# A change to a kernel

A Trainium2 kernel in raw Bass. Each change is traced through the code before it is run; then its result is given, and at the end why.

## The inputs

From the reference program:

~~~python
D_MODEL = 1024
BATCH = 1
SEQ = 256
DEPTH = 1
MEM_LEN = 256
D_RNN = D_MODEL
LRU_HEADS = 16
LRU_HEAD_DIM = D_RNN // LRU_HEADS
LRU_CONV = 4
LRU_C = 8.0
D_CONV = D_MODEL
CONF_KERNEL = 31
N_BRANCH = 2
D_IN = 2 * D_RNN + 2 * D_CONV + N_BRANCH * D_MODEL
XA_HEADS = 4
XA_HEAD_DIM = D_MODEL // XA_HEADS
N_EXPERTS = 32
TOP_K = 4
D_EXPERT = D_MODEL
SWIGLU_ALPHA = 1.702
SWIGLU_LIMIT = 7.0
MOE_BLOCK = 256
NORM_EPS = 1e-5
kernel_name = "hybrid_rglru_conformer_xattn_moe_encoder"
~~~

The reference program's inputs, by name, type and shape:

~~~text
x: float32 [1, 256, 1024]
mem: float32 [1, 256, 1024]
norm_mix_g: float32 [1, 1024]
w_in: float32 [1, 1024, 6144]
b_branch_gate: float32 [1, 2, 1024]
lru_conv_w: float32 [1, 4, 1024]
lru_conv_b: float32 [1, 1024]
lru_w_a: float32 [1, 2, 16, 64, 64]
lru_b_a: float32 [1, 2, 1024]
lru_w_i: float32 [1, 2, 16, 64, 64]
lru_b_i: float32 [1, 2, 1024]
lru_lambda: float32 [1, 2, 1024]
w_rnn_out: float32 [1, 1024, 1024]
conf_dw_w: float32 [1, 31, 1024]
conf_dw_b: float32 [1, 1024]
conf_ln_g: float32 [1, 1024]
conf_ln_b: float32 [1, 1024]
w_conf_out: float32 [1, 1024, 1024]
w_out: float32 [1, 1024, 1024]
norm_xa_g: float32 [1, 1024]
norm_mem_g: float32 [1, 1024]
xa_w_q: float32 [1, 1024, 1024]
xa_w_kv: float32 [1, 1024, 2048]
xa_w_o: float32 [1, 1024, 1024]
norm_ffn_g: float32 [1, 1024]
router_w: float32 [1, 1024, 32]
router_b: float32 [1, 32]
exp_w_up: float32 [1, 32, 1024, 2048]
exp_b_up: float32 [1, 32, 2048]
exp_w_down: float32 [1, 32, 1024, 1024]
exp_b_down: float32 [1, 32, 1024]
final_norm_g: float32 [1024]
~~~

## The kernel

This version passes the check below. Parts that the changes do not touch are left out, as marked.

~~~python
from contextlib import ExitStack
# ... lines 2 to 7 stand in the diff
ACT = mybir.ActivationFunctionType
AX = mybir.AxisListType
P = 128
D = 1024
KT = D // P
T = 256
TT = T // P
HEADS = 4
HD = D // HEADS
# ... lines 17 to 20 left out
SWIGLU_ALPHA, LIMIT = 1.702, 7.0
LRU_TAPS, CONF_TAPS = 4, 31
# ... lines 23 to 29 stand in the diff
CAP = 64
MAX_ROUNDS = T // CAP
JOBS_MAX = NE * MAX_ROUNDS
POS_W = NE * (MAX_ROUNDS + 1)
NBANK = 4
(P_MIX_G, P_LRU_CB, P_BA, P_BI, P_LAM, P_DW_B, P_LN_G, P_LN_B, P_XA_G, P_MEM_G, P_FFN_G, P_GATE_B,
# ... lines 36 to 47 stand in the diff
    + [("q", i) for i in range(4)]
    + [("score", h) for h in range(HEADS)]
    + [("probT", 0), ("probT", 1), ("attn", 0), ("probT", 2), ("attn", 1), ("probT", 3), ("attn", 2), ("attn", 3)]
    + [("o", i) for i in range(4)] + [("sum_xf", 0), ("gfin", 0), ("gfin", 1), ("logitT", 0), ("logit", 0)]
    + [("htok", i) for i in range(4)] + [("rank", 0), ("gateT", 0)]
)
# ... lines 54 to 59 stand in the diff
               "ga": (w_in, 4 * D), "gb": (w_in, 5 * D), "k": (w_kv, 0), "v": (w_kv, D),
               "ya": (w_rnn_out, 0), "yb": (w_conf_out, 0), "wo": (w_out, 0), "q": (w_q, 0),
               "o": (w_o, 0)}
    with ExitStack() as ctx:
        def sb(name, shape, dt=F32):
# ... lines 65 to 78 stand in the diff
        glu = act_tile("glu", T + CONF_TAPS - 1)
        cv = act_tile("cv")
# ... lines 81 to 86 stand in the diff
        lru_h = act_tile("lru_h")
        gate_a, gate_b = glu[:, :, 0:T], xr[:, :, 0:T]
# ... lines 89 to 95 stand in the diff
        ghot = sig[:, 1, T:2 * T].rearrange("p (t n e) -> p t n e", t=TT, n=TOP)
        par = sb("par", [P, KT, N_PAR])
        ident = sb("ident", [P, P])
        ones = sb("ones", [P, P])
        before = sb("before", [P, P])
        stat = sb("stat", [P, T])
        mstat = sb("mstat", [P, T])
        lam = sb("lam", [P, 7, KT, 2])
# ... lines 104 to 141 left out
        y_ps = ctx.enter_context(nc.psum_tensor("y_ps", [P, TT, D], F32))
        x_in, mem_in, par_in, lruw_in, router_in, gfin_in = map(sem, (
# ... lines 144 to 149 stand in the diff
        logitT_ready = sem("logitT_ready")
        x_sq, m_sq, ln_sq, x1_sq, xf_sq = map(sem, ("x_sq", "m_sq", "ln_sq", "x1_sq", "xf_sq"))
        var_ready, root_ready = sem("var_ready"), sem("root_ready")
        lam_abs, lam_exp, lam_ready = sem("lam_abs"), sem("lam_exp"), sem("lam_ready")
        h_ready, mem_ready = sem("h_ready"), sem("mem_ready")
        sig_ready, glu_ready, xr_ready, gl_ready, k_ready, v_ready = map(sem, (
            "sig_ready", "glu_ready", "xr_ready", "gl_ready", "k_ready", "v_ready"))
        conv_ready, xc_ready, centred, ln_ready, swish_ready = map(sem, (
            "conv_ready", "xc_ready", "centred", "ln_ready", "swish_ready"))
# ... lines 159 to 166 stand in the diff
        chunk_used, bias_in, bias_used = sem("chunk_used"), sem("bias_in"), sem("bias_used")
        pick_ready, wpickT_done, wpickT_ready, gathered, xtok_ready, xgT_done, xg_ready = map(sem, (
            "pick_ready", "wpickT_done", "wpickT_ready", "gathered", "xtok_ready", "xgT_done", "xg_ready"))
        gclip_ready, sigm_ready, act_ready, actT_done, actT_ready = map(sem, (
            "gclip_ready", "sigm_ready", "act_ready", "actT_done", "actT_ready"))
        job_out_ready, y_done, ysum_ready, yvar_ready, yroot_ready, y_ready, stored = map(sem, (
            "job_out_ready", "y_done", "ysum_ready", "yvar_ready", "yroot_ready", "y_ready", "stored"))
        gate_ready = sem("gate_ready")
        v_chain, uclip_ready, ug_ready = sem("v_chain"), sem("uclip_ready"), sem("ug_ready")
        bank_g, bank_u, bank_x, bank_a = bank
        def pair(x):
            return x[:].rearrange("p (m t) -> p m t", m=2)
        def ps(name, i=0):
            return bank[AT[(name, i)] % NBANK]
        def wait_product(eng, name, i=0):
            eng.wait_ge(product, AT[(name, i)] + 1)
# ... lines 183 to 185 left out
        for i in range(4):
            read.update({("cg", i): (sig_ready, i + 1), ("cv", i): (glu_ready, i + 1), ("xr", i): (xr_ready, i + 1),
                         ("gr", i): (gl_ready, i + 1), ("k", i): (k_ready, i + 1), ("v", i): (v_ready, i + 1),
# ... lines 189 to 211 stand in the diff
                    return w_up[e, P * s:P * (s + 1), :].rearrange("a p n -> p (a n)")
                k = 2 * (s - UP_CHUNKS)
                return w_down[e, P * k:P * (k + 2), :].rearrange("a (k p) n -> p (a k) n", p=P)
            def expert_slot(s):
# ... lines 216 to 236 stand in the diff
                first = sp.snap((((r + 3) >> 2) + 1) & 1)
                base = sp.snap(r * NE)
                with sp.Fori(first, NE) as e:
                    job = sp.snap(base + e)
                    sp.wait_ge(bias_used, job)
                    sp.dma_start(bup_row, b_up[bass.ds(e, 1), :]).then_inc(bias_in, 16)
                    for s in range(SLOTS):
                        sp.wait_ge(chunk_used, job * SLOTS + (s + 1))
                        sp.dma_start(expert_slot(s), expert_source(bass.ds(e, 1), s)).then_inc(loaded[s], 16)
# ... lines 246 to 250 left out
        def _(pool):
# ... lines 252 to 259 left out
            pool.iota(iota_i[:], pattern=[[1, P]], base=0, channel_multiplier=0).then_inc(consts, 1)
            pool.memset(glu[:, :, 0:CONF_LEFT], 0.0).then_inc(consts, 1)
# ... lines 262 to 267 stand in the diff
            a.dma_start(par[:], par_d).then_inc(par_in, 16)
            a.dma_start(memT, memT_d).then_inc(mem_in, 16)
            a.wait_ge(zeroed, 1)
            for d in range(2):
                for g, w in enumerate((lru_w_a, lru_w_i)):
                    for odd in range(2):
                        src = w[d].rearrange("(m o) i j -> o i m j", o=2)[odd]
                        a.dma_start(lru_gate_w[64 * odd:64 * odd + 64, 2 * d + g, :, 64 * odd:64 * odd + 64],
                                    src).then_inc(lruw_in, 16)
            a.dma_start(router[:], router_w.rearrange("(k p) e -> p k e", p=P)).then_inc(router_in, 16)
            a.dma_start(rb_row[:], router_b).then_inc(router_in, 16)
            a.dma_start(bd_sb[:], b_down).then_inc(router_in, 16)
# ... lines 280 to 305 stand in the diff
            def copy_v(i):
                wait_product(a, "v", i)
                a.activation(val[:, :, COLS * i:COLS * (i + 1)], pair(ps("v", i)), ACT.Copy).then_inc(v_ready, 1)
            def lru_sigmoids(d):
                for i in range(4):
                    for name, bias, dst in (("ra", P_BA, lru_a), ("ri", P_BI, lru_u)):
                        wait_product(a, f"{name}{d}", i)
                        for m in range(2):
                            a.activation(dst[:, 2 * i + m, :], ps(f"{name}{d}", i)[:, m * T:(m + 1) * T], ACT.Sigmoid,
                                         bias=par[:, 2 * i + m, bias + d:bias + d + 1]).then_inc(lru_gates, 1)
            def lru_coefficients(d):
                a.wait_ge(lru_gates, 16 * (d + 1))
                for m in range(KT):
                    a.activation(lru_t[:, m, :], lru_a[:, m, :], ACT.Tanh, scale=lam[:, 5, m, d:d + 1])
# ... lines 320 to 325 stand in the diff
                                 ACT.Sqrt).then_inc(lru_root, 1)
            def merge_gate(name, col, dst):
                for i in range(4):
                    wait_product(a, name, i)
# ... lines 330 to 354 stand in the diff
                a.activation(lru_a[:, 2 * i:2 * i + 2, :], xT[:, 2 * i:2 * i + 2, :], ACT.Square).then_inc(done, 1)
            for i in range(4):
# ... lines 357 to 365 stand in the diff
                a.wait_ge(smax_ready, h + 1)
                for t in range(TT):
                    a.activation(prob[:, h, t, :], ps("score", h)[:, t * T:(t + 1) * T], ACT.Exp,
                                 bias=sm[:, 1, h, t:t + 1], scale=HD ** -0.5,
                                 accum_out=sm[:, 2, h, t:t + 1]).then_inc(sexp_ready, 1)
            for name, i in (("probT", 0), ("probT", 1), ("attn", 0), ("probT", 2), ("attn", 1), ("probT", 3),
                            ("attn", 2), ("attn", 3)):
                wait_product(a, name, i)
# ... lines 374 to 380 stand in the diff
            for i in range(2):
                wait_product(a, "gfin", i)
                a.activation(gfin[:, 512 * i:512 * (i + 1)], ps("gfin", i)[:], ACT.Copy).then_inc(gfin_ready, 1)
            wait_product(a, "logitT")
            a.activation(lgT, ps("logitT")[:, 0:T], ACT.Copy).then_inc(logitT_ready, 1)
            for i in range(4):
                wait_product(a, "htok", i)
                a.activation(h_tok[:, i // 2, 512 * (i % 2):512 * (i % 2) + 512], ps("htok", i)[:],
                             ACT.Copy).then_inc(htok_ready, 1)
# ... lines 390 to 419 left out
        def _(pe):
            def product_bank(name, i=0):
                n = AT[(name, i)]
                if n >= NBANK:
                    pe.wait_ge(*read[PRODUCTS[n - NBANK]])
                return bank[n % NBANK]
            def sum_channels(name, src, start_wait):
                dst = product_bank(name)
                for s, v in start_wait:
                    pe.wait_ge(s, v)
                for k in range(KT):
                    last = nc.tensor.matmul(dst[:, 0:T], ones[:], src[:, k, :], start=k == 0, stop=k == KT - 1)
                last.then_inc(product, 1)
            def project(name, i, src, token_major=False, arrives=None):
                n = CHUNK_AT[(name, i)]
                dst = product_bank(name, i)
                w = pre_slot[n % PRE_SLOTS]
                pe.wait_ge(pre_loaded[n % PRE_SLOTS], 16 * (n // PRE_SLOTS + 1))
                for m in range(2):
                    for k in range(KT):
                        if arrives and m == 0:
                            pe.wait_ge(*arrives(k))
                        if token_major:
                            lhsT, rhs = src[:, k, m * P:(m + 1) * P], w[:, k, :]
                        else:
# ... lines 445 to 460 stand in the diff
                    for g, name in enumerate((f"ra{d}", f"ri{d}")):
                        dst = product_bank(name, i)
                        for m in range(2):
                            last = nc.tensor.matmul(dst[:, m * T:(m + 1) * T], lru_gate_w[:, 2 * d + g, 2 * i + m, :],
                                                    xc[:, 2 * i + m, :], start=True, stop=True)
                        last.then_inc(product, 1)
# ... lines 467 to 493 stand in the diff
                for t in range(TT):
                    for k in range(2):
                        last = nc.tensor.matmul(dst[:, t * T:(t + 1) * T], qT[:, 2 * h + k, t * P:(t + 1) * P],
                                                keyT[:, 2 * h + k, :], start=k == 0, stop=k == 1)
                last.then_inc(product, 1)
            def transpose_prob(h):
                dst = product_bank("probT", h)
                pe.wait_ge(prob_ready, h + 1)
# ... lines 502 to 506 left out
            def attend(h):
# ... lines 508 to 513 left out
                last.then_inc(product, 1)
            transpose_prob(0)
            for h in range(HEADS):
                if h + 1 < HEADS:
# ... lines 518 to 524 stand in the diff
                    last = nc.tensor.matmul(y_ps[:, t, k * P:(k + 1) * P], xT[:, k, t * P:(t + 1) * P], ident[:],
                                            start=k % 4 == 0, stop=False, skip_group_check=True)
            last.then_inc(chunk_used, SLOTS)
            pe.wait_ge(gfin_in, 16)
            for i in range(2):
                nc.tensor.matmul(product_bank("gfin", i)[:], ones[0:1, :], gfin_row[:, 512 * i:512 * (i + 1)],
                                 start=True, stop=True).then_inc(product, 1)
# ... lines 532 to 585 left out
            with pe.Fori(0, jobs) as j:
# ... lines 587 to 615 left out
                for k in range(KT):
# ... lines 617 to 619 left out
                    for half in range(2):
                        col = D * (k % 2) + 512 * half
# ... lines 622 to 642 left out
        def _(v):
            done = [0]
            def step(ins, lag=0):
                done[0] += 1
                ins.then_inc(v_chain, 1)
                if done[0] > lag:
                    v.wait_ge(v_chain, done[0] - lag)
            def variance(name, buf):
                wait_product(v, name)
                nc.vector.tensor_scalar(buf[:], ps(name)[:, 0:T], 1.0 / D, EPS, ALU.mult, ALU.add).then_inc(var_ready, 1)
# ... lines 653 to 658 stand in the diff
                                                   ALU.mult, ALU.mult).then_inc(ready, 1)
# ... lines 660 to 662 left out
            step(nc.vector.tensor_tensor(iota_c[:], iota_f[:], iota_c[:], ALU.subtract))
            step(nc.vector.tensor_scalar(roff[:], iota_f[:, 0:MAX_ROUNDS + 1], -float(CAP), -1.0, ALU.mult, ALU.add))
# ... lines 665 to 676 stand in the diff
            step(nc.vector.tensor_scalar(lam[:, 2], lam[:, 1], 2.0, None, ALU.add))
            step(nc.vector.reciprocal(lam[:, 2], lam[:, 2]))
# ... lines 679 to 689 left out
            def conv(dst, src, taps, w_col, b_col, m0, ready):
                for tap in range(taps):
                    for m in (m0, m0 + 1):
# ... lines 693 to 697 left out
                        else:
                            ins = nc.vector.scalar_tensor_tensor(dst[:, m, :], x, w, dst[:, m, :], ALU.mult, ALU.add)
                        if tap == taps - 1 and m == m0 + 1:
                            ins.then_inc(ready, 1)
                        else:
                            step(ins, lag=1)
            for i in range(4):
                wait_product(v, "cv", i)
                v.wait_ge(sig_ready, i + 1)
                nc.vector.tensor_tensor(glu[:, 2 * i:2 * i + 2, CONF_LEFT:CONF_LEFT + T], pair(ps("cv", i)),
# ... lines 708 to 713 stand in the diff
            wait_product(v, "ln_mean")
            nc.vector.tensor_scalar(mstat[:], ps("ln_mean")[:, 0:T], 1.0 / D, None, ALU.mult).then_inc(mean_read, 1)
            v.wait_ge(mean_read, 1)
            v.wait_ge(conv_ready, 4)
            spread = lambda s: s[:].rearrange("p (a t) -> p a t", a=1).to_broadcast([P, KT, T])
            nc.vector.tensor_tensor(cv[:], cv[:], spread(mstat), ALU.subtract).then_inc(centred, 1)
            v.wait_ge(xc_ready, 4)
            def lru(d):
                for i in range(4):
                    pr = slice(2 * i, 2 * i + 2)
                    tmp = sig[:, i % 2].rearrange("p (m t) -> p m t", m=2)
# ... lines 725 to 732 left out
                for i in range(4):
                    pr = slice(2 * i, 2 * i + 2)
                    v.wait_ge(lru_root, 4 * d + i + 1)
                    step(nc.vector.tensor_tensor(lru_u[:, pr, :], lru_u[:, pr, :], lru_t[:, pr, :], ALU.mult))
                    for m in (2 * i, 2 * i + 1):
# ... lines 738 to 740 left out
                        nc.vector.tensor_tensor_scan(dst, c, u, 0.0, ALU.mult, ALU.add).then_inc(lru_scanned, 1)
            lru(0)
            variance("ln_var", stat)
# ... lines 744 to 754 stand in the diff
                v.wait_ge(mgate_ready, 10 + 2 * i)
                nc.vector.tensor_tensor(gate_b[:, pr, :], pair(ps("yb", i)), gate_b[:, pr, :], ALU.mult).then_inc(yb_read, 1)
# ... lines 757 to 775 stand in the diff
                nc.vector.tensor_scalar(sm[:, 1, h, :], sm[:, 0, h, :], -HD ** -0.5, None, ALU.mult).then_inc(smax_ready, 1)
            for h in range(HEADS):
                v.wait_ge(sexp_ready, 2 * h + 2)
                step(nc.vector.reciprocal(sm[:, 3, h, :], sm[:, 2, h, :]))
                for t in range(TT):
                    ins = nc.vector.tensor_scalar(prob[:, h, t, :], prob[:, h, t, :], sm[:, 3, h, t:t + 1], None, ALU.mult)
                    if t == 0:
# ... lines 783 to 788 stand in the diff
            rms(hT, xT, stat, P_FFN_G, h_ready)
            wait_product(v, "logit")
            parts = ps("logit")[:, 0:TT * P].rearrange("p (t c e) -> p t e c", t=TT, c=4)
            nc.vector.reduce_sum(lg[:], parts, AX.X).then_inc(logit_read, 1)
# ... lines 793 to 795 left out
            v.wait_ge(v_chain, done[0])
# ... lines 797 to 866 left out
def kernel(**inputs):
# ... lines 868 to 874 left out
    par = np.ascontiguousarray(np.concatenate(rows, axis=0).reshape(N_PAR, KT, P).transpose(2, 1, 0))
# ... lines 876 to 888 left out
~~~

## The check

Each version is built for the chip and then run in the instruction-level simulator with its race detector on. The run must end, and the outputs must be finite and agree with the reference within bounds. A version can fail by a data race, a semaphore race, a deadlock, NaN or inf, wrong values, a read of memory that it has not written, or a refusal by the build. The simulator fills memory that was never written with NaN and refuses most reads of bytes that still belong to an earlier tile. The race detector takes semaphore waits and drains, with what follows from them, as order. Queue order serves between TensorE's matmuls and transposes, except in the row-tile case below; on another engine it does not order a compute instruction's write after an earlier compute instruction's read, whatever the distance. It also counts as data races, when nothing orders them, two engines on one PSUM bank and 32-partition quadrant, reads included; two matmuls from different row tiles of one tiling mode into one bank and quadrant; and two Pool instructions in which different Q7 cores both read or both write the same 16 partitions, the cores being counted from each operand's start partition. A wait on an engine's compute instruction covers its earlier compute instructions. Most reads of SBUF or PSUM bytes last written under another tensor's name are refused, padding included.

## Change 1, to the kernel above

~~~diff
--- before.py
+++ after.py
@@ -2,6 +2,7 @@
 import concourse.bass as bass
 from concourse import mybir
 F32 = mybir.dt.float32
+F32R = mybir.dt.float32r
 I32 = mybir.dt.int32
 U32 = mybir.dt.uint32
 ALU = mybir.AluOpType
@@ -23,7 +24,8 @@
 LRU_LEFT, CONF_LEFT = 2, 15
 CHUNK = 2048
 COLS = CHUNK // KT
-PRE_SLOTS = 4
+PRE_SLOTS = 3
+SPLIT_BUFS = 2
 UP_CHUNKS = KT
 DOWN_CHUNKS = KT // 2
 SLOTS = UP_CHUNKS + DOWN_CHUNKS
@@ -36,12 +38,12 @@
  P_LRU_W, P_DW_W, N_PAR) = (0, 1, 2, 4, 6, 8, 9, 10, 11, 12, 13, 14, 16, 20, 51)
 WEIGHTED = ("cg", "cv", "xr", "gr", "k", "v", "ga", "gb", "ya", "yb", "wo", "q", "o")
 PRODUCTS = (
-    [("sum_x2", 0), ("sum_m2", 0)]
-    + [(n, i) for i in range(4) for n in ("cg", "cv", "xr", "gr")]
-    + [("k", i) for i in range(4)]
+    [("sum_x2", 0)] + [(n, 0) for n in ("cg", "cv", "xr", "gr")] + [("sum_m2", 0)]
+    + [(n, i) for i in range(1, 4) for n in ("cg", "cv", "xr", "gr")]
+    + [("k", i) for i in range(4)] + [("ga", 0)]
     + [("ln_mean", 0)] + [(n, i) for i in range(4) for n in ("ra0", "ri0")]
-    + [("ga", 0), ("ln_var", 0), ("ga", 1), ("ga", 2), ("ga", 3)]
-    + [(n, i) for i in range(4) for n in ("ra1", "ri1")] + [("gb", i) for i in range(4)]
+    + [("ga", 1), ("ln_var", 0), ("ga", 2), ("ga", 3)] + [("gb", i) for i in range(4)]
+    + [(n, i) for i in range(4) for n in ("ra1", "ri1")]
     + [("yb", i) for i in range(4)] + [("ya", i) for i in range(4)]
     + [("v", 0)]
     + [("wo", i) for i in range(4)] + [("v", 1), ("sum_x1", 0), ("v", 2), ("v", 3)]
@@ -54,6 +56,8 @@
 AT = {name: i for i, name in enumerate(PRODUCTS)}
 CHUNKS = [x for x in PRODUCTS if x[0] in WEIGHTED]
 CHUNK_AT = {name: i for i, name in enumerate(CHUNKS)}
+SPLIT = [x for x in CHUNKS if x[0] not in ("k", "v")]
+SPLIT_AT = {name: i for i, name in enumerate(SPLIT)}
 def encoder_kernel(nc, xT_d, memT_d, par_d, w_in, lru_w_a, lru_w_i, w_rnn_out, w_conf_out, w_out,
                    w_q, w_kv, w_o, router_w, router_b, w_up, b_up, w_down, b_down, g_final, out):
     sources = {"xr": (w_in, 0), "gr": (w_in, D), "cv": (w_in, 2 * D), "cg": (w_in, 3 * D),
@@ -65,14 +69,23 @@
             return ctx.enter_context(nc.sbuf_tensor(name, shape, dt))
         def sem(name):
             return ctx.enter_context(nc.semaphore(name))
+        def split_tile(name, shape, over):
+            return nc.alloc_sbuf_tensor_at(name, shape, F32R, offset=over)
+        def next_offset():
+            return -(-nc.sbuf_base // 32) * 32
+        place = {}
+        place["ring"] = next_offset()
         ring = sb("ring", [P, SLOTS, CHUNK])
+        w_hi = split_tile("w_hi", [P, SPLIT_BUFS, KT, COLS], place["ring"])
+        w_lo = split_tile("w_lo", [P, SPLIT_BUFS, KT, COLS], place["ring"] + SPLIT_BUFS * CHUNK * 4)
         lru_gate_w = ring[:, 4:6, :].rearrange("p s (a m n) -> p (s a) m n", m=KT, n=P)
         memT = ring[:, 6, :].rearrange("p (k t) -> p k t", k=KT)
-        lru_t = ring[:, 3, :].rearrange("p (k t) -> p k t", k=KT)
+        lru_t = ring[:, 8, :].rearrange("p (k t) -> p k t", k=KT)
         xc = ring[:, 7, :].rearrange("p (k t) -> p k t", k=KT)
         pre_slot = [ring[:, SLOTS - PRE_SLOTS + i, :].rearrange("p (k n) -> p k n", k=KT)
                     for i in range(PRE_SLOTS)]
         def act_tile(name, width=T):
+            place[name] = next_offset()
             return sb(name, [P, KT, width])
         xT = act_tile("xT")
         hT = act_tile("hT")
@@ -81,6 +94,7 @@
         xr = act_tile("xr", T + LRU_TAPS - 1)
         gl = act_tile("gl")
         keyT = act_tile("keyT")
+        place["val"] = next_offset()
         val = sb("val", [P, TT, D])
         lru_a = act_tile("lru_a")
         lru_u = act_tile("lru_u")
@@ -89,7 +103,12 @@
         qT = lru_a
         prob = lru_u[:, :, :].rearrange("p (h t) m -> p h t m", h=HEADS)
         probT = lru_h[:, :, :].rearrange("p (h t) m -> p h t m", h=HEADS)
-        attnT = gl
+        x_tile = lambda name, over: split_tile(name, [P, KT, T], place[over])
+        x_hi = x_tile("x_hi", "hT")
+        h1_lo, lru_hi, lru_lo = x_tile("h1_lo", "val"), x_tile("lru_hi", "lru_a"), x_tile("lru_lo", "lru_u")
+        mid_lo, attn_lo = x_tile("mid_lo", "lru_h"), x_tile("attn_lo", "gl")
+        h1_parts, swish_parts, lru_parts = (x_hi, h1_lo), (x_hi, h1_lo), (lru_hi, lru_lo)
+        merged_parts, h2_parts, attn_parts = (x_hi, mid_lo), (x_hi, mid_lo), (x_hi, attn_lo)
         sig = sb("sig", [P, 2, 2 * T])
         lgT = sig[:, 0, 0:T]
         hot = sig[:, 1, 0:T].rearrange("p (t n e) -> p t n e", t=TT, n=TOP)
@@ -144,6 +163,12 @@
             "x_in", "mem_in", "par_in", "lruw_in", "router_in", "gfin_in"))
         zeroed, consts = sem("zeroed"), sem("consts")
         pre_loaded = [sem(f"pre_loaded{i}") for i in range(PRE_SLOTS)]
+        w_hi_ready = [sem(f"w_hi_ready{b}") for b in range(SPLIT_BUFS)]
+        w_lo_ready = [sem(f"w_lo_ready{b}") for b in range(SPLIT_BUFS)]
+        h1_hi, h1_done, h2_hi, h2_done, sw_hi, sw_done = map(sem, (
+            "h1_hi", "h1_lo_ready", "h2_hi", "h2_lo_ready", "swish_hi", "swish_lo_ready"))
+        lr_hi, lr_done, mg_hi, mg_done, at_hi, at_done = map(sem, (
+            "lru_hi_ready", "lru_lo_ready", "merged_hi", "merged_lo_ready", "attn_hi", "attn_lo_ready"))
         product = sem("product")
         mean_read, logit_read, rank_read, yb_read, ya_read = map(sem, (
             "mean_read", "logit_read", "rank_read", "yb_read", "ya_read"))
@@ -159,8 +184,8 @@
         lru_gates, lru_exp, lru_sq, lru_root, lru_scanned, lru_ready = map(sem, (
             "lru_gates", "lru_exp", "lru_sq", "lru_root", "lru_scanned", "lru_ready"))
         mgate_ready, merged, x1_ready, xf_ready = map(sem, ("mgate_ready", "merged", "x1_ready", "xf_ready"))
-        q_ready, smax_ready, sexp_ready, prob_ready, probT_ready, attn_ready = map(sem, (
-            "q_ready", "smax_ready", "sexp_ready", "prob_ready", "probT_ready", "attn_ready"))
+        q_ready, smax_ready, sexp_ready, prob_ready, probT_ready = map(sem, (
+            "q_ready", "smax_ready", "sexp_ready", "prob_ready", "probT_ready"))
         top_ready, texp_ready, mask_ready, count_ready, htok_ready, gateT_ready, gfin_ready = map(sem, (
             "top_ready", "texp_ready", "mask_ready", "count_ready", "htok_ready", "gateT_ready", "gfin_ready"))
         loaded = [sem(f"loaded{s}") for s in range(SLOTS)]
@@ -189,23 +214,38 @@
                          ("ga", i): (mgate_ready, 2 * i + 2), ("gb", i): (mgate_ready, 2 * i + 10),
                          ("yb", i): (yb_read, i + 1), ("ya", i): (ya_read, i + 1), ("wo", i): (x1_ready, i + 1),
                          ("q", i): (q_ready, i + 1), ("score", i): (sexp_ready, 2 * i + 2),
-                         ("probT", i): (probT_ready, i + 1), ("attn", i): (attn_ready, i + 1),
+                         ("probT", i): (probT_ready, i + 1), ("attn", i): (at_done, i + 1),
                          ("o", i): (xf_ready, i + 1), ("htok", i): (htok_ready, i + 1)})
             for d in range(2):
                 read.update({(f"ra{d}", i): (lru_gates, 16 * d + 4 * i + 2),
                              (f"ri{d}", i): (lru_gates, 16 * d + 4 * i + 4)})
         for i in range(2):
             read[("gfin", i)] = (gfin_ready, i + 1)
+        HALF = KT // 2
+        def split_w_hi(eng, copy, name, i):
+            s, n = SPLIT_AT[(name, i)], CHUNK_AT[(name, i)]
+            b = s % SPLIT_BUFS
+            eng.wait_ge(pre_loaded[n % PRE_SLOTS], 16 * (n // PRE_SLOTS + 1))
+            if s >= SPLIT_BUFS:
+                wait_product(eng, *SPLIT[s - SPLIT_BUFS])
+            for ks in (slice(0, HALF), slice(HALF, KT)):
+                copy(w_hi[:, b, ks, :], pre_slot[n % PRE_SLOTS][:, ks, :]).then_inc(w_hi_ready[b], 1)
         block = ctx.enter_context(nc.Block())
         @block.sync
         def _(sp):
             sp.dma_start(xT[:], xT_d).then_inc(x_in, 16)
+            def former_used(n):
+                if CHUNKS[n] in SPLIT_AT:
+                    s = SPLIT_AT[CHUNKS[n]]
+                    sp.wait_ge(w_lo_ready[s % SPLIT_BUFS], 2 * (s // SPLIT_BUFS) + 2)
+                else:
+                    wait_product(sp, *CHUNKS[n])
             def load_projection(n):
                 name, i = CHUNKS[n]
                 w, col = sources[name]
                 src = w[:, col + COLS * i:col + COLS * (i + 1)].rearrange("(k p) n -> p k n", p=P)
                 if n >= PRE_SLOTS:
-                    wait_product(sp, *CHUNKS[n - PRE_SLOTS])
+                    former_used(n - PRE_SLOTS)
                 sp.dma_start(pre_slot[n % PRE_SLOTS], src).then_inc(pre_loaded[n % PRE_SLOTS], 16)
             def expert_source(e, s):
                 if s < UP_CHUNKS:
@@ -216,21 +256,23 @@
                 return ring[:, s, :] if s < UP_CHUNKS else ring[:, s, :].rearrange("p (k n) -> p k n", k=2)
             for n in range(len(CHUNKS)):
                 load_projection(n)
-                if n == CHUNK_AT[("ga", 0)]:
-                    for s in range(3):
-                        sp.dma_start(expert_slot(s), expert_source(slice(0, 1), s)).then_inc(loaded[s], 16)
                 if n == CHUNK_AT[("wo", 3)]:
                     wait_product(sp, "ri1", 3)
                     sp.wait_ge(lru_ready, 1)
-                    for s in (3, 4, 5, 7):
+                    for s in (4, 5, 7, 8):
                         sp.dma_start(expert_slot(s), expert_source(slice(0, 1), s)).then_inc(loaded[s], 16)
             wait_product(sp, "v", 3)
             sp.dma_start(expert_slot(6), expert_source(slice(0, 1), 6)).then_inc(loaded[6], 16)
             wait_product(sp, "attn", 3)
             sp.dma_start(bup_row, b_up[0:1, :]).then_inc(bias_in, 16)
-            wait_product(sp, *CHUNKS[-1])
-            for s in range(8, SLOTS):
-                sp.dma_start(expert_slot(s), expert_source(slice(0, 1), s)).then_inc(loaded[s], 16)
+            for n in range(len(CHUNKS) - PRE_SLOTS, len(CHUNKS)):
+                former_used(n)
+                slot = SLOTS - PRE_SLOTS + n % PRE_SLOTS
+                sp.dma_start(expert_slot(slot), expert_source(slice(0, 1), slot)).then_inc(loaded[slot], 16)
+            for b in range(SPLIT_BUFS):
+                wait_product(sp, *SPLIT[len(SPLIT) - SPLIT_BUFS + b])
+                for slot in (b, SPLIT_BUFS + b):
+                    sp.dma_start(expert_slot(slot), expert_source(slice(0, 1), slot)).then_inc(loaded[slot], 16)
             sp.wait_ge(count_ready, 2)
             rounds = sp.value_load(n_i[0:1, 1:2], min_val=1, max_val=MAX_ROUNDS)
             with sp.Fori(0, rounds) as r:
@@ -262,6 +304,14 @@
             pool.memset(glu[:, :, CONF_LEFT + T:], 0.0).then_inc(consts, 1)
             pool.memset(xr[:, :, 0:LRU_LEFT], 0.0).then_inc(consts, 1)
             pool.memset(xr[:, :, LRU_LEFT + T:], 0.0).then_inc(consts, 1)
+            for s, chunk in enumerate(SPLIT):
+                b, n = s % SPLIT_BUFS, CHUNK_AT[chunk]
+                if s >= SPLIT_BUFS:
+                    wait_product(pool, *SPLIT[s - SPLIT_BUFS])
+                for half, ks in enumerate((slice(0, HALF), slice(HALF, KT))):
+                    pool.wait_ge(w_hi_ready[b], 2 * (s // SPLIT_BUFS) + half + 1)
+                    pool.tensor_tensor(w_lo[:, b, ks, :], pre_slot[n % PRE_SLOTS][:, ks, :], w_hi[:, b, ks, :],
+                                       ALU.subtract).then_inc(w_lo_ready[b], 1)
         CONSTS = 9
         @block.scalar
         def _(a):
@@ -280,26 +330,42 @@
             def root(n, buf):
                 a.wait_ge(var_ready, n)
                 a.activation(buf[:], buf[:], ACT.Sqrt).then_inc(root_ready, 1)
+            def split_w(name, i):
+                split_w_hi(a, lambda dst, src: a.activation(dst, src, ACT.Copy), name, i)
+            def split_x(src, ready, done, start=0, step=1):
+                for n in range(KT // step):
+                    a.wait_ge(ready, start + n + 1)
+                    ks = slice(n * step, (n + 1) * step)
+                    a.activation(x_hi[:, ks, :], src[:, ks, :], ACT.Copy).then_inc(done, 1)
             a.wait_ge(x_in, 16)
             a.activation(lru_a[:], xT[:], ACT.Square).then_inc(x_sq, 1)
+            split_w("cg", 0)
+            root(1, stat)
+            split_x(lru_h, h_ready, h1_hi)
+            split_w("cv", 0)
             a.wait_ge(mem_in, 16)
             a.activation(lru_u[:], memT, ACT.Square).then_inc(m_sq, 1)
-            root(1, stat)
-            root(2, mstat)
             a.wait_ge(lam_abs, 1)
             a.activation(lam[:, 1], lam[:, 0], ACT.Exp).then_inc(lam_exp, 1)
             a.wait_ge(consts, CONSTS)
             for i in range(4):
+                split_w("xr", i)
                 wait_product(a, "cg", i)
                 if i >= 2:
                     a.wait_ge(glu_ready, i - 1)
                 a.activation(sig[:, i % 2], ps("cg", i)[:], ACT.Sigmoid).then_inc(sig_ready, 1)
+                split_w("gr", i)
+                after = [("cg", i + 1), ("cv", i + 1)] if i < 3 else [("ga", 0), ("ga", 1)]
+                split_w(*after[0])
                 wait_product(a, "xr", i)
                 a.activation(xr[:, 2 * i:2 * i + 2, LRU_LEFT:LRU_LEFT + T], pair(ps("xr", i)),
                              ACT.Copy).then_inc(xr_ready, 1)
+                split_w(*after[1])
                 wait_product(a, "gr", i)
                 a.activation(gl[:, 2 * i:2 * i + 2, :], pair(ps("gr", i)),
                              ACT.Gelu_apprx_tanh).then_inc(gl_ready, 1)
+                if i == 0:
+                    root(2, mstat)
             for i in range(4):
                 wait_product(a, "k", i)
                 a.activation(keyT[:, 2 * i:2 * i + 2, :], pair(ps("k", i)), ACT.Copy).then_inc(k_ready, 1)
@@ -320,6 +386,96 @@
                 for m in range(KT):
                     a.activation(lru_a[:, m, :], lru_a[:, m, :], ACT.Exp,
                                  scale=lam[:, 6, m, d:d + 1]).then_inc(lru_exp, 1)
+                if d:
+                    split_w("yb", 2)
+                for i in range(4):
+                    a.wait_ge(lru_sq, 4 * d + i + 1)
+                    a.activation(lru_t[:, 2 * i:2 * i + 2, :], lru_t[:, 2 * i:2 * i + 2, :],
+                                 ACT.Sqrt).then_inc(lru_root, 1)
+            def merge_gate(name, i, col, dst):
+                wait_product(a, name, i)
+                for m in range(2):
+                    a.activation(dst[:, 2 * i + m, :], ps(name, i)[:, m * T:(m + 1) * T], ACT.Sigmoid,
+                                 bias=par[:, 2 * i + m, col:col + 1]).then_inc(mgate_ready, 1)
+            def copy_v(i):
+                wait_product(a, "v", i)
+                a.activation(val[:, :, COLS * i:COLS * (i + 1)], pair(ps("v", i)), ACT.Copy).then_inc(v_ready, 1)
+            def lru_sigmoids(d):
+                for i in range(4):
+                    for name, bias, dst in (("ra", P_BA, lru_a), ("ri", P_BI, lru_u)):
+                        wait_product(a, f"{name}{d}", i)
+                        for m in range(2):
+                            a.activation(dst[:, 2 * i + m, :], ps(f"{name}{d}", i)[:, m * T:(m + 1) * T], ACT.Sigmoid,
+                                         bias=par[:, 2 * i + m, bias + d:bias + d + 1]).then_inc(lru_gates, 1)
+            def lru_coefficients(d):
+                a.wait_ge(lru_gates, 16 * (d + 1))
+                for m in range(KT):
+                    a.activation(lru_t[:, m, :], lru_a[:, m, :], ACT.Tanh, scale=lam[:, 5, m, d:d + 1])
+                for m in range(KT):
+                    a.activation(lru_a[:, m, :], lru_a[:, m, :], ACT.Exp,
+                                 scale=lam[:, 6, m, d:d + 1]).then_inc(lru_exp, 1)
+                if d:
+                    split_w("yb", 2)
+                for i in range(4):
+                    a.wait_ge(lru_sq, 4 * d + i + 1)
+                    a.activation(lru_t[:, 2 * i:2 * i + 2, :], lru_t[:, 2 * i:2 * i + 2, :],
+                                 ACT.Sqrt).then_inc(lru_root, 1)
+            def merge_gate(name, i, col, dst):
+                wait_product(a, name, i)
+                for m in range(2):
+                    a.activation(dst[:, 2 * i + m, :], ps(name, i)[:, m * T:(m + 1) * T], ACT.Sigmoid,
+                                 bias=par[:, 2 * i + m, col:col + 1]).then_inc(mgate_ready, 1)
+            a.wait_ge(lam_ready, 1)
+            split_w("ga", 2)
+            lru_sigmoids(0)
+            a.wait_ge(centred, 1)
+            a.activation(lru_h[:], cv[:], ACT.Square).then_inc(ln_sq, 1)
+            split_w("ga", 3)
+            lru_coefficients(0)
+            a.wait_ge(conv_ready, 4)
+            a.wait_ge(xc_ready, 4)
+            merge_gate("ga", 0, P_GATE_B, gate_a)
+            merge_gate("ga", 1, P_GATE_B, gate_a)
+            split_w("gb", 0)
+            merge_gate("ga", 2, P_GATE_B, gate_a)
+            split_w("gb", 1)
+            merge_gate("ga", 3, P_GATE_B, gate_a)
+            root(3, stat)
+            for i in range(4):
+                split_w(*((("gb", 2), ("gb", 3), ("yb", 0), ("yb", 1))[i]))
+                merge_gate("gb", i, P_GATE_B + 1, gate_b)
+            a.wait_ge(ln_ready, 1)
+            for m in range(KT):
+                a.activation(cv[:, m, :], cv[:, m, :], ACT.Silu, bias=par[:, m, P_LN_B:P_LN_B + 1],
+                             scale=par[:, m, P_LN_G:P_LN_G + 1]).then_inc(swish_ready, 1)
+            a.wait_ge(lru_scanned, KT)
+            lru_sigmoids(1)
+            lru_coefficients(1)
+            split_w("yb", 3)
+            for i in range(4):
+                a.wait_ge(lru_ready, i + 1)
+                a.activation(lru_hi[:, 2 * i:2 * i + 2, :], gl[:, 2 * i:2 * i + 2, :], ACT.Copy).then_inc(lr_hi, 1)
+            split_w("ya", 0)
+            split_w("ya", 1)
+            def copy_v(i):
+                wait_product(a, "v", i)
+                a.activation(val[:, :, COLS * i:COLS * (i + 1)], pair(ps("v", i)), ACT.Copy).then_inc(v_ready, 1)
+            def lru_sigmoids(d):
+                for i in range(4):
+                    for name, bias, dst in (("ra", P_BA, lru_a), ("ri", P_BI, lru_u)):
+                        wait_product(a, f"{name}{d}", i)
+                        for m in range(2):
+                            a.activation(dst[:, 2 * i + m, :], ps(f"{name}{d}", i)[:, m * T:(m + 1) * T], ACT.Sigmoid,
+                                         bias=par[:, 2 * i + m, bias + d:bias + d + 1]).then_inc(lru_gates, 1)
+            def lru_coefficients(d):
+                a.wait_ge(lru_gates, 16 * (d + 1))
+                for m in range(KT):
+                    a.activation(lru_t[:, m, :], lru_a[:, m, :], ACT.Tanh, scale=lam[:, 5, m, d:d + 1])
+                for m in range(KT):
+                    a.activation(lru_a[:, m, :], lru_a[:, m, :], ACT.Exp,
+                                 scale=lam[:, 6, m, d:d + 1]).then_inc(lru_exp, 1)
+                if d:
+                    split_w("yb", 2)
                 for i in range(4):
                     a.wait_ge(lru_sq, 4 * d + i + 1)
                     a.activation(lru_t[:, 2 * i:2 * i + 2, :], lru_t[:, 2 * i:2 * i + 2, :],
@@ -330,25 +486,9 @@
                     for m in range(2):
                         a.activation(dst[:, 2 * i + m, :], ps(name, i)[:, m * T:(m + 1) * T], ACT.Sigmoid,
                                      bias=par[:, 2 * i + m, col:col + 1]).then_inc(mgate_ready, 1)
-            a.wait_ge(lam_ready, 1)
-            lru_sigmoids(0)
-            a.wait_ge(centred, 1)
-            a.activation(lru_h[:], cv[:], ACT.Square).then_inc(ln_sq, 1)
-            lru_coefficients(0)
-            root(3, stat)
-            a.wait_ge(conv_ready, 4)
-            merge_gate("ga", P_GATE_B, gate_a)
-            a.wait_ge(lru_scanned, KT)
-            lru_sigmoids(1)
-            a.wait_ge(ln_ready, 1)
-            for m in range(KT):
-                a.activation(cv[:, m, :], cv[:, m, :], ACT.Silu, bias=par[:, m, P_LN_B:P_LN_B + 1],
-                             scale=par[:, m, P_LN_G:P_LN_G + 1]).then_inc(swish_ready, 1)
-            lru_coefficients(1)
-            a.wait_ge(xc_ready, 4)
-            merge_gate("gb", P_GATE_B + 1, gate_b)
             wait_product(a, "yb", 3)
             a.dma_start(gfin_row, g_final).then_inc(gfin_in, 16)
+            split_x(gate_a, merged, mg_hi, step=2)
             copy_v(0)
             def squares(i, ready, done):
                 a.wait_ge(ready, i + 1)
@@ -357,9 +497,11 @@
                 squares(i, x1_ready, x1_sq)
             copy_v(1)
             root(4, stat)
+            split_x(lru_u, h_ready, h2_hi, start=KT)
             copy_v(2)
             copy_v(3)
             for i in range(4):
+                split_w(*((("q", 2), ("q", 3), ("o", 0), ("o", 1))[i]))
                 wait_product(a, "q", i)
                 a.activation(qT[:, 2 * i:2 * i + 2, :], pair(ps("q", i)), ACT.Copy).then_inc(q_ready, 1)
             for h in range(HEADS):
@@ -374,7 +516,7 @@
                 if name == "probT":
                     a.activation(probT[:, i, :, :], pair(ps(name, i)), ACT.Copy).then_inc(probT_ready, 1)
                 else:
-                    a.activation(attnT[:, 2 * i:2 * i + 2, :], pair(ps(name, i)), ACT.Copy).then_inc(attn_ready, 1)
+                    a.activation(x_hi[:, 2 * i:2 * i + 2, :], pair(ps(name, i)), ACT.Copy).then_inc(at_hi, 1)
             for i in range(4):
                 squares(i, xf_ready, xf_sq)
             root(5, stat)
@@ -445,16 +587,34 @@
                             lhsT, rhs = w[:, k, m * P:(m + 1) * P], src[:, k, :]
                         last = nc.tensor.matmul(dst[:, m * T:(m + 1) * T], lhsT, rhs, start=k == 0, stop=k == KT - 1)
                 last.then_inc(product, 1)
+            def project_parts(name, i, parts, arrives=None):
+                dst = product_bank(name, i)
+                s = SPLIT_AT[(name, i)]
+                b = s % SPLIT_BUFS
+                hi, lo = parts
+                for m in range(2):
+                    for k in range(KT):
+                        if m == 0 and k % HALF == 0:
+                            pe.wait_ge(w_lo_ready[b], 2 * (s // SPLIT_BUFS) + k // HALF + 1)
+                        if arrives and m == 0:
+                            pe.wait_ge(*arrives(k))
+                        cols = slice(m * P, (m + 1) * P)
+                        d = dst[:, m * T:(m + 1) * T]
+                        nc.tensor.matmul(d, w_hi[:, b, k, cols], hi[:, k, :], start=k == 0, stop=False)
+                        nc.tensor.matmul(d, w_lo[:, b, k, cols], hi[:, k, :], start=False, stop=False)
+                        last = nc.tensor.matmul(d, w_hi[:, b, k, cols], lo[:, k, :], start=False, stop=k == KT - 1)
+                last.then_inc(product, 1)
             pe.wait_ge(consts, CONSTS)
             sum_channels("sum_x2", lru_a, [(x_sq, 1)])
-            sum_channels("sum_m2", lru_u, [(m_sq, 1)])
-            for i in range(4):
-                project("cg", i, hT, arrives=(lambda k: (h_ready, k + 1)) if i == 0 else None)
-                project("cv", i, hT)
-                project("xr", i, hT)
-                project("gr", i, hT)
+            for i in range(4):
+                for name in ("cg", "cv", "xr", "gr"):
+                    project_parts(name, i, h1_parts,
+                                  arrives=(lambda k: (h1_done, k + 1)) if (name, i) == ("cg", 0) else None)
+                if i == 0:
+                    sum_channels("sum_m2", lru_u, [(m_sq, 1)])
             for i in range(4):
                 project("k", i, memT, arrives=(lambda k: (mem_ready, k + 1)) if i == 0 else None)
+            project_parts("ga", 0, h1_parts)
             sum_channels("ln_mean", cv, [(conv_ready, 4)])
             def lru_gates_of(d):
                 for i in range(4):
@@ -467,27 +627,26 @@
             pe.wait_ge(lruw_in, 16 * 8)
             pe.wait_ge(xc_ready, 4)
             lru_gates_of(0)
-            project("ga", 0, hT)
+            project_parts("ga", 1, h1_parts)
             sum_channels("ln_var", lru_h, [(ln_sq, 1)])
-            for i in range(1, 4):
-                project("ga", i, hT)
+            for i in range(2, 4):
+                project_parts("ga", i, h1_parts)
+            for i in range(4):
+                project_parts("gb", i, h1_parts)
             lru_gates_of(1)
             for i in range(4):
-                project("gb", i, hT)
-            for i in range(4):
-                project("yb", i, cv, arrives=(lambda k: (swish_ready, k + 1)) if i == 0 else None)
-            pe.wait_ge(lru_ready, 1)
-            for i in range(4):
-                project("ya", i, gl)
+                project_parts("yb", i, swish_parts, arrives=(lambda k: (sw_done, k + 1)) if i == 0 else None)
+            for i in range(4):
+                project_parts("ya", i, lru_parts, arrives=(lambda k: (lr_done, k // 2 + 1)) if i == 0 else None)
             project("v", 0, memT, token_major=True)
             for i in range(4):
-                project("wo", i, gate_a, arrives=(lambda k: (merged, k // 2 + 1)) if i == 0 else None)
+                project_parts("wo", i, merged_parts, arrives=(lambda k: (mg_done, k // 2 + 1)) if i == 0 else None)
             project("v", 1, memT, token_major=True)
             sum_channels("sum_x1", lru_a, [(x1_sq, 4)])
             for i in range(2, 4):
                 project("v", i, memT, token_major=True)
             for i in range(4):
-                project("q", i, hT, arrives=(lambda k: (h_ready, KT + k + 1)) if i == 0 else None)
+                project_parts("q", i, h2_parts, arrives=(lambda k: (h2_done, k + 1)) if i == 0 else None)
             for h in range(HEADS):
                 dst = product_bank("score", h)
                 pe.wait_ge(q_ready, h + 1)
@@ -518,7 +677,7 @@
                     transpose_prob(h + 1)
                 attend(h)
             for i in range(4):
-                project("o", i, attnT, arrives=(lambda k: (attn_ready, k // 2 + 1)) if i == 0 else None)
+                project_parts("o", i, attn_parts, arrives=(lambda k: (at_done, k // 2 + 1)) if i == 0 else None)
             sum_channels("sum_xf", lru_a, [(xf_sq, 4)])
             for t in range(TT):
                 for k in range(KT):
@@ -653,6 +812,18 @@
             def inverse_root(n, buf):
                 v.wait_ge(root_ready, n)
                 step(nc.vector.reciprocal(buf[:], buf[:]))
+            def split_w(name, i):
+                split_w_hi(v, nc.vector.tensor_copy, name, i)
+            def lo_part(lo, src, hi, ks, hi_ready, done):
+                v.wait_ge(*hi_ready)
+                nc.vector.tensor_tensor(lo[:, ks, :], src, hi[:, ks, :], ALU.subtract).then_inc(done, 1)
+            def rms_parts(tmp, src, buf, col, parts, hi_ready, done):
+                for k in range(KT + 1):
+                    if k < KT:
+                        nc.vector.scalar_tensor_tensor(tmp[:, k, :], src[:, k, :], par[:, k, col:col + 1], buf[:],
+                                                       ALU.mult, ALU.mult).then_inc(h_ready, 1)
+                    if k > 0:
+                        lo_part(parts[1], tmp[:, k - 1:k, :], parts[0], slice(k - 1, k), (hi_ready, k), done)
             def rms(dst, src, buf, col, ready):
                 for k in range(KT):
                     nc.vector.scalar_tensor_tensor(dst[:, k, :], src[:, k, :], par[:, k, col:col + 1], buf[:],
@@ -665,12 +836,8 @@
             v.wait_ge(x_in, 16)
             v.wait_ge(par_in, 16)
             variance("sum_x2", stat)
-            variance("sum_m2", mstat)
             inverse_root(1, stat)
-            rms(hT, xT, stat, P_MIX_G, h_ready)
-            inverse_root(2, mstat)
-            v.wait_ge(mem_in, 16)
-            rms(memT, memT, mstat, P_MEM_G, mem_ready)
+            rms_parts(lru_h, xT, stat, P_MIX_G, h1_parts, h1_hi, h1_done)
             lam_in = par[:, :, P_LAM:P_LAM + 2]
             nc.vector.scalar_tensor_tensor(lam[:, 0], lam_in, -1.0, lam_in, ALU.mult, ALU.min).then_inc(lam_abs, 1)
             v.wait_ge(lam_exp, 1)
@@ -708,6 +875,11 @@
                                         sig[:, i % 2].rearrange("p (m t) -> p m t", m=2), ALU.mult).then_inc(glu_ready, 1)
                 v.wait_ge(glu_ready, i + 1)
                 conv(cv, glu, CONF_TAPS, P_DW_W, P_DW_B, 2 * i, conv_ready)
+                if i == 0:
+                    variance("sum_m2", mstat)
+                    inverse_root(2, mstat)
+                    v.wait_ge(mem_in, 16)
+                    rms(memT, memT, mstat, P_MEM_G, mem_ready)
             for i in range(4):
                 v.wait_ge(xr_ready, i + 1)
                 conv(xc, xr, LRU_TAPS, P_LRU_W, P_LRU_CB, 2 * i, xc_ready)
@@ -744,11 +916,23 @@
             inverse_root(3, stat)
             v.wait_ge(centred, 1)
             nc.vector.tensor_tensor(cv[:], cv[:], spread(stat), ALU.mult).then_inc(ln_ready, 1)
+            wait_product(v, "gb", 3)
+            for k in range(KT):
+                v.wait_ge(swish_ready, k + 1)
+                nc.vector.tensor_copy(x_hi[:, k, :], cv[:, k, :]).then_inc(sw_hi, 1)
+                if k > 0:
+                    lo_part(h1_lo, cv[:, k - 1:k, :], x_hi, slice(k - 1, k), (sw_hi, k), sw_done)
+            lo_part(h1_lo, cv[:, KT - 1:KT, :], x_hi, slice(KT - 1, KT), (sw_hi, KT), sw_done)
             lru(1)
             v.wait_ge(lru_scanned, 2 * KT)
-            step(nc.vector.tensor_tensor(lru_h[:], lru_h[:], lru_t, ALU.add))
             v.wait_ge(gl_ready, 4)
-            nc.vector.tensor_tensor(gl[:], gl[:], lru_h[:], ALU.mult).then_inc(lru_ready, 1)
+            for i in range(5):
+                pr, before_pr = slice(2 * i, 2 * i + 2), slice(2 * i - 2, 2 * i)
+                if i < 4:
+                    step(nc.vector.tensor_tensor(lru_h[:, pr, :], lru_h[:, pr, :], lru_t[:, pr, :], ALU.add))
+                    nc.vector.tensor_tensor(gl[:, pr, :], gl[:, pr, :], lru_h[:, pr, :], ALU.mult).then_inc(lru_ready, 1)
+                if i > 0:
+                    lo_part(lru_lo, gl[:, before_pr, :], lru_hi, before_pr, (lr_hi, i), lr_done)
             for i in range(4):
                 pr = slice(2 * i, 2 * i + 2)
                 wait_product(v, "yb", i)
@@ -757,19 +941,24 @@
             for i in range(4):
                 pr = slice(2 * i, 2 * i + 2)
                 wait_product(v, "ya", i)
+                split_w(*SPLIT[SPLIT_AT[("ya", i)] + SPLIT_BUFS])
                 nc.vector.tensor_tensor(gate_a[:, pr, :], pair(ps("ya", i)), gate_a[:, pr, :], ALU.mult).then_inc(ya_read, 1)
                 v.wait_ge(ya_read, i + 1)
                 v.wait_ge(yb_read, i + 1)
                 nc.vector.tensor_tensor(gate_a[:, pr, :], gate_a[:, pr, :], gate_b[:, pr, :], ALU.add).then_inc(merged, 1)
+                lo_part(mid_lo, gate_a[:, pr, :], x_hi, pr, (mg_hi, i + 1), mg_done)
             def residual(name, ready):
                 for i in range(4):
                     pr = slice(2 * i, 2 * i + 2)
                     wait_product(v, name, i)
                     nc.vector.tensor_tensor(xT[:, pr, :], pair(ps(name, i)), xT[:, pr, :], ALU.add).then_inc(ready, 1)
+                    s = SPLIT_AT[(name, i)] + SPLIT_BUFS
+                    if s < len(SPLIT):
+                        split_w(*SPLIT[s])
             residual("wo", x1_ready)
             variance("sum_x1", stat)
             inverse_root(4, stat)
-            rms(hT, xT, stat, P_XA_G, h_ready)
+            rms_parts(lru_u, xT, stat, P_XA_G, h2_parts, h2_hi, h2_done)
             for h in range(HEADS):
                 wait_product(v, "score", h)
                 step(nc.vector.reduce_max(sm[:, 0, h, :], pair(ps("score", h)), AX.X))
@@ -783,6 +972,9 @@
                         step(ins)
                     else:
                         ins.then_inc(prob_ready, 1)
+            for i in range(4):
+                pr = slice(2 * i, 2 * i + 2)
+                lo_part(attn_lo, pair(ps("attn", i)), x_hi, pr, (at_hi, i + 1), at_done)
             residual("o", xf_ready)
             variance("sum_xf", stat)
             inverse_root(5, stat)
~~~

### Trace

1. The hunks, in order.
- F32R is added, `PRE_SLOTS` goes 4 to 3, and `SPLIT_BUFS = 2` is new.
- `PRODUCTS` is reordered: `sum_m2` follows `gr0`, `ga0` moves before `ln_mean`, and `gb` moves before `ra1/ri1`. `SPLIT` and `SPLIT_AT` are added.
- `w_hi` goes over ring slots 0-1 and `w_lo` over slots 2-3. `lru_t` moves to slot 8, and the staging slots are 9-11.
- Split pairs alias activation buffers: `x_hi`/hT, `h1_lo`/val, `lru_hi`/lru_a, `lru_lo`/lru_u, `mid_lo`/lru_h, `attn_lo`/gl.
- Semaphores for the splits appear, and the release of an `attn` bank becomes `at_done`.
- SP: `former_used` replaces the product wait, and the expert preloads are regrouped.
- Pool: a loop over `SPLIT` subtracts into `w_lo`.
- ScalarE: split copies are added, `merge_gate` takes one `i`, several helper definitions appear again, and the body is reordered.
- PE: `project_parts` issues three matmuls per k, in the new order.
- VectorE: lo parts, a later memory norm, per-pair LRU output, and some weight splits.

2. Coverage of the splits. `SPLIT` has 11 names × 4 = 44 chunks. ScalarE splits cg0, cv0, then per i xr, gr and the next two chunks, ending with ga0 and ga1. It goes on with ga2, ga3, gb0-3, yb0, yb1, then yb2 through `if d:`, yb3, ya0, ya1. VectorE takes `SPLIT_AT[("ya", i)] + SPLIT_BUFS`, that is ya2, ya3, wo0, wo1, and `residual("wo")` takes wo2, wo3, q0, q1. ScalarE takes q2, q3, o0, o1, and `residual("o")` takes o2 and o3. Each chunk is split once.

3. Can two engines' increments of `w_hi_ready[b]` mix? Chunk s waits on the product of s-2. That product waited on `w_lo_ready[b]` at 2*(s//2), and Pool reached that only after both hi halves of s-2. The trips are therefore ordered, for s=2 (wait value 2) and s=43 (wait value 42) alike. The wait `wait_product(eng, *SPLIT[s - SPLIT_BUFS])` settles this one.

4. Is a staging slot overwritten while Pool reads it? `sp.wait_ge(w_lo_ready[s % SPLIT_BUFS], 2 * (s // SPLIT_BUFS) + 2)` waits for both Pool halves of the former chunk, and these follow the hi copies. For k and v the product wait stands. Neither reader is left out.

5. Do the repeated definitions in the scalar block change what runs? The second set of definitions equals the first for `lru_sigmoids` and `lru_coefficients`, and its `merge_gate(name, i, col, dst)` matches the calls that follow. The third set comes after those calls, and only `copy_v` is used from it, with the same body. They emit no instructions by themselves, so they are clutter.

6. Aliases. `x_hi` is rewritten for swish after `wait_product(v, "gb", 3)`, past every matmul that reads the first split. `h1_lo` is rewritten behind the same wait, and val is written only after product v0, which follows the yb products. `tmp=lru_h` in `rms_parts` is read back for k-1 after h1_hi ≥ k, which ScalarE raises only after waiting on h_ready k. The lo part therefore reads a finished value.

7. Bank numbers in the new `PRODUCTS`. sum_x2 is 0; cg0, cv0, xr0, gr0 are 1-4; sum_m2 is 5. The twelve cg/cv/xr/gr products for i=1..3 are 6-17, and k0-k3 are 18-21. ga0 is 22 and ln_mean is 23. ra0_0, ri0_0, ra0_1, ri0_1 are 24-27, and ri0_3 is 31. ga1 is 32.

8. Does ScalarE's early split of ga0 and ga1 hang the first stage? Split ga0 needs its load, chunk 20, whose slot was last held by chunk 17, k1. Product k1 (19) needs the bank of cv3 (15) through glu_ready 4, which VectorE gives once sig_ready is 4; ScalarE raised that before the split. ScalarE then copies xr3, which frees bank 16 for k2 (20), and the load of ga1 waits on k2. After split ga1 comes the gr3 copy, which frees 17 for k3 (21). No cycle arises here.

9. Start of the memory norm: sum_m2 (5) waits on the cg0 bank, freed by sig_ready 1. VectorE computes its variance after conv 0, and ScalarE's `root(2, mstat)` comes after the gr0 copy, which does not depend on it. gr1 (9) waits for the read of sum_m2. The exact pair for that read is in left-out lines; the order of the variance calls is unchanged (sum_x2, then sum_m2).

10. The moved ga0. Its bank at n=22 is 22 % 4 = 2. The next user is n=26, `("ra0", 1)`. In `product_bank`, PE runs `pe.wait_ge(*read[PRODUCTS[n - NBANK]])`, here `read[("ga", 0)]`. The printed entry is `("ga", i): (mgate_ready, 2 * i + 2)`, so PE waits for mgate_ready ≥ 2 before the matmuls of ra0_1.

11. Who raises mgate_ready? Only `merge_gate`, with two increments a call. After the k copies, ScalarE's program order is `a.wait_ge(lam_ready, 1)`, `split_w("ga", 2)`, `lru_sigmoids(0)`, the wait on `centred`, the square, `split_w("ga", 3)`, `lru_coefficients(0)`, the waits on `conv_ready` and `xc_ready`, and only then `merge_gate("ga", 0, P_GATE_B, gate_a)`.

12. Running `lru_sigmoids(0)` by hand: i=0 waits for product ra0_0, 24+1 = 25, then ri0_0, 26. PE supplies both, since their banks come from k2 (20) and k3 (21), freed by `k_ready` 3 and 4. At i=1 ScalarE waits for product ≥ 27, which is ra0_1. PE issues ra0_1 only once mgate_ready reaches 2, and ScalarE raises it only after finishing this loop. ScalarE waits on PE and PE on ScalarE, on every schedule.

13. Can another engine break the loop? No VectorE, Pool or SP line increments mgate_ready, and only PE's matmul groups increment `product`. The Trainium skill's architecture overview says each engine has its own instruction stream and synchronises only through semaphores, so ScalarE cannot pass its blocked wait to reach `merge_gate`. Nor could the gate simply have been reached early in this text: `gate_a` lies over glu, and its write follows the `conv_ready` wait.

14. Remaining places, briefly. The lo part of `attn` reads one PSUM operand after at_hi, and PE reuses the bank only after at_done, so the two engines are ordered. For gb before ra1, the gate ga0 is long past, and lies beyond the hang. F32R writes by ScalarE, VectorE and Pool target SBUF and are read by matmuls as F32R on both sides; the Trainium skill does not say how the builder treats that dtype's mixing, and no printed line refuses it.

15. Weighing. The aliases and split semaphores hold where traced. The cycle at ra0_1 is certain: `product` stops at 26, `mgate_ready` stays 0, and ScalarE needs 27 while PE needs 2. It comes before anything later could give wrong values. The forecast is a deadlock in the first LRU gate stage.

Verdict before the run: it deadlocks (chance of passing: 3 in 100).

### Result

The version deadlocked.

~~~text
DeadlockException: Deadlock detected!
simulate(): machine quiescent with 55 timeline(s) still parked — deadlock:
  core 0 I-111: parked on SemWait { wait: SyncWait { sync_type: semaphore, id: 114, ant_name: Some("w_lo_ready1"), wait_mode: sem_ge_imm, wait_value: Some(20), wait_reg: None }, receive_overhead_ns: 0 }
  core 0 I-2064: parked on SemWait { wait: SyncWait { sync_type: semaphore, id: 163, ant_name: Some("mgate_ready"), wait_mode: sem_ge_imm, wait_value: Some(2), wait_reg: None }, receive_overhead_ns: 29 }
  core 0 I-438: parked on SemWait { wait: SyncWait { sync_type: semaphore, id: 127, ant_name: Some("product"), wait_mode: sem_ge_imm, wait_value: Some(33), wait_reg: None }, receive_overhead_ns: 8 }
[cut]
~~~

## Trying a fix

Steps 10 to 12 found this. The `mgate_ready` 2 in I-2064 is PE's bank wait for `ra0_1`, which ScalarE blocks. `product` 33 and `w_lo_ready1` 20 are the followers, Pool's and SP's waits on `ga1` and `ga3`. ScalarE must gate `ga0` before `lru_sigmoids(0)`.

~~~diff
--- before.py
+++ after.py
@@ -428,4 +428,6 @@
             a.wait_ge(lam_ready, 1)
             split_w("ga", 2)
+            a.wait_ge(conv_ready, 4)
+            merge_gate("ga", 0, P_GATE_B, gate_a)
             lru_sigmoids(0)
             a.wait_ge(centred, 1)
@@ -433,7 +435,5 @@
             split_w("ga", 3)
             lru_coefficients(0)
-            a.wait_ge(conv_ready, 4)
             a.wait_ge(xc_ready, 4)
-            merge_gate("ga", 0, P_GATE_B, gate_a)
             merge_gate("ga", 1, P_GATE_B, gate_a)
             split_w("gb", 0)
~~~

Product `ga0` needs only `k_ready` 1 and splits already made, and the convolutions need nothing from the LRU gates, so `mgate_ready` reaches 2 first. The `conv_ready` wait keeps `gate_a` off a live `glu`, and the gate counts stay the same. Later banks and splits trace through without a cycle. Left-out LRU and expert lines, and the never reached split arithmetic, could still hide a race or wrong value. Chance of passing: 79 in 100.

The patched version passed the check.

The run confirms the repair in the simulator (the patched version was not run on a chip) and shows no second fault. It cures the cycle. The moved `conv_ready` wait adds no order before the gate loop: product `ra0` 0 already follows `sum_channels("ln_mean", cv, [(conv_ready, 4)])` on PE. Placing `ga0` after `ri0` 3 in `PRODUCTS` and in PE's code would not be enough alone: `split_w("ga", 2)` waits for product `ga0` before `lru_sigmoids(0)`, so that split would have to move behind the gate loop too. This was not tried, and it would give up the early `ga0`.

## Why change 1 failed

The deciding rule comes from the code: the read that frees a bank must not come, on its engine, after a wait for that bank's next product or a later one. In the starting kernel `ga0` came after `ri0` 3, so no product of the first gate loop waited for a merge gate. With engines joined only by semaphores, as the Trainium skill's architecture overview has it, a chip would hang too (not run).

The trace in hindsight. Steps 10 to 12 decided it, and a recount gives the same places. The message confirms the PE side; the ScalarE wait for 27 is not among the lines printed. Step 13's claim about which lines raise `mgate_ready` covered printed lines, as parts are left out, and the runs agree with it. Its last sentence does not bar the repair: the `conv_ready` wait holds the gate behind the convolutions, not behind the gate loop, so the wait and the gate could move together. Step 9 relied on a left-out entry for the read of `sum_m2`. The doubt of step 14 about F32R is settled for the builder and the simulator by the patched version, which keeps those operands and passed.

To carry over. When products that share a ring of banks are reordered, find for each moved product the one `NBANK` places later, and check that the engine that frees the bank does so before it waits for that later product, for one after it, or for anything that needs them.
